# Attention rewritten to work on head pairs, with softmax normalised before the transpose and the value product written directly in feature-major layout

A Trainium2 kernel in Tile, reviewed for correctness before it was run.

## The reference

~~~python
import jax
import jax.numpy as jnp
from jax import lax
import numpy as np
D_MODEL = 1024
BATCH = 1
SEQ = 256
DEPTH = 1
N_HEADS = 16
HEAD_DIM = D_MODEL // N_HEADS
ATTN_WIDTH = N_HEADS * HEAD_DIM
CONV_CHANNELS = D_MODEL
CONV_WIDTH = 31
MOBA_BLOCK = 256
MOBA_TOPK = 3
Q_CHUNK = 32
D_FF = 2816
EPS = 1e-6
NEG_INF = -1e30
IN_COLS = 2 * CONV_CHANNELS + 3 * ATTN_WIDTH + 2 * D_MODEL
SPLITS = (
    CONV_CHANNELS,
    2 * CONV_CHANNELS,
    2 * CONV_CHANNELS + ATTN_WIDTH,
    2 * CONV_CHANNELS + 2 * ATTN_WIDTH,
    2 * CONV_CHANNELS + 3 * ATTN_WIDTH,
    2 * CONV_CHANNELS + 3 * ATTN_WIDTH + D_MODEL,
)
kernel_name = 'hybrid_conformer_conv_moba_block'
def rms_norm(x, g):
    xf = x.astype(jnp.float32)
    y = xf * lax.rsqrt(jnp.mean(xf * xf, axis=-1, keepdims=True) + EPS)
    return (y * g.astype(jnp.float32)).astype(x.dtype)
def layer_norm(x, g, b):
    xf = x.astype(jnp.float32)
    mu = jnp.mean(xf, axis=-1, keepdims=True)
    var = jnp.mean(jnp.square(xf - mu), axis=-1, keepdims=True)
    y = (xf - mu) * lax.rsqrt(var + EPS)
    return (y * g.astype(jnp.float32) + b.astype(jnp.float32)).astype(x.dtype)
def swiglu(h, w_gate, w_up, w_down):
    return (jax.nn.silu(h @ w_gate) * (h @ w_up)) @ w_down
def causal_depthwise_conv(u, w, b):
    y = lax.conv_general_dilated(
        u, w[:, None, :], window_strides=(1,), padding=[(CONV_WIDTH - 1, 0)],
        dimension_numbers=('NWC', 'WIO', 'NWC'), feature_group_count=u.shape[-1])
    return y + b
def moba_attention(q, k, v):
    b, s, h, d = q.shape
    s_pad = -(-s // MOBA_BLOCK) * MOBA_BLOCK
    nb = s_pad // MOBA_BLOCK
    topk = min(MOBA_TOPK, nb)
    pad = ((0, 0), (0, s_pad - s), (0, 0), (0, 0))
    q, k, v = [jnp.pad(t, pad).transpose(0, 2, 1, 3) for t in (q, k, v)]
    kb = k.reshape(b, h, nb, MOBA_BLOCK, d)
    vb = v.reshape(b, h, nb, MOBA_BLOCK, d)
    k_mean = jnp.mean(kb.astype(jnp.float32), axis=3)
    gate = jnp.einsum('bhsd,bhnd->bhsn', q.astype(jnp.float32), k_mean)
    q_blk = jnp.arange(s_pad) // MOBA_BLOCK
    fully_past = jnp.arange(nb)[None, :] < q_blk[:, None]
    gate = jnp.where(fully_past, gate, -jnp.inf)
    _, sel = lax.top_k(gate, topk)
    sel_valid = sel < q_blk[:, None]
    n_chunks = s_pad // Q_CHUNK
    scale = d ** -0.5
    bi = jnp.arange(b)[:, None, None, None]
    hi = jnp.arange(h)[None, :, None, None]
    def to_chunks(t):
        return jnp.moveaxis(t.reshape(b, h, n_chunks, Q_CHUNK, *t.shape[3:]), 2, 0)
    def step(args):
        c, q_c, sel_c, valid_c = args
        q0 = c * Q_CHUNK
        own = q0 // MOBA_BLOCK
        k_own = lax.dynamic_index_in_dim(kb, own, axis=2, keepdims=False)
        v_own = lax.dynamic_index_in_dim(vb, own, axis=2, keepdims=False)
        q_pos = q0 + jnp.arange(Q_CHUNK)
        k_pos = own * MOBA_BLOCK + jnp.arange(MOBA_BLOCK)
        s_own = jnp.einsum('bhqd,bhkd->bhqk', q_c, k_own).astype(jnp.float32) * scale
        s_own = jnp.where(k_pos[None, :] <= q_pos[:, None], s_own, NEG_INF)
        k_sel = kb[bi, hi, sel_c]
        v_sel = vb[bi, hi, sel_c]
        s_sel = jnp.einsum('bhqd,bhqnkd->bhqnk', q_c, k_sel).astype(jnp.float32) * scale
        s_sel = jnp.where(valid_c[..., None], s_sel, NEG_INF)
        logits = jnp.concatenate([s_own, s_sel.reshape(b, h, Q_CHUNK, topk * MOBA_BLOCK)], axis=-1)
        p = jax.nn.softmax(logits, axis=-1)
        p_own = p[..., :MOBA_BLOCK]
        p_sel = p[..., MOBA_BLOCK:].reshape(b, h, Q_CHUNK, topk, MOBA_BLOCK)
        o = (jnp.einsum('bhqk,bhkd->bhqd', p_own, v_own.astype(jnp.float32))
             + jnp.einsum('bhqnk,bhqnkd->bhqd', p_sel, v_sel.astype(jnp.float32)))
        return o.astype(q_c.dtype)
    out = lax.map(step, (jnp.arange(n_chunks), to_chunks(q), to_chunks(sel), to_chunks(sel_valid)))
    out = out.transpose(1, 0, 3, 2, 4).reshape(b, s_pad, h * d)[:, :s]
    return out
def hybrid_layer(x, ffn1_norm, ffn1_w_gate, ffn1_w_up, ffn1_w_down, mix_norm, w_in,
                 conv_dw, conv_dw_bias, conv_ln_gain, conv_ln_bias, w_conv_proj,
                 q_norm, k_norm, w_attn_proj, w_out,
                 ffn2_norm, ffn2_w_gate, ffn2_w_up, ffn2_w_down):
    b, s, _ = x.shape
    x = x + 0.5 * swiglu(rms_norm(x, ffn1_norm), ffn1_w_gate, ffn1_w_up, ffn1_w_down)
    h = rms_norm(x, mix_norm)
    proj = h @ w_in
    conv_a, conv_b, q, k, v, gate_a, gate_b = jnp.split(proj, SPLITS, axis=-1)
    u = conv_a * jax.nn.sigmoid(conv_b)
    u = causal_depthwise_conv(u, conv_dw, conv_dw_bias)
    u = jax.nn.silu(layer_norm(u, conv_ln_gain, conv_ln_bias))
    y_a = u @ w_conv_proj
    q = rms_norm(q.reshape(b, s, N_HEADS, HEAD_DIM), q_norm)
    k = rms_norm(k.reshape(b, s, N_HEADS, HEAD_DIM), k_norm)
    v = v.reshape(b, s, N_HEADS, HEAD_DIM)
    y_b = moba_attention(q, k, v) @ w_attn_proj
    mixed = jax.nn.sigmoid(gate_a) * y_a + jax.nn.sigmoid(gate_b) * y_b
    x = x + mixed @ w_out
    x = x + 0.5 * swiglu(rms_norm(x, ffn2_norm), ffn2_w_gate, ffn2_w_up, ffn2_w_down)
    return x
def setup_inputs(seed: int = 0) -> dict:
    key = jax.random.key(seed)
    ks = jax.random.split(key, 20)
    L = DEPTH
    f32 = jnp.float32
    def normal(k, shape, fan_in):
        return jax.random.normal(k, shape, f32) * (fan_in ** -0.5)
    def gain(k, n):
        return 1.0 + 0.02 * jax.random.normal(k, (L, n), f32)
    def bias(k, n):
        return 0.02 * jax.random.normal(k, (L, n), f32)
    return {
        'x': jax.random.normal(ks[0], (BATCH, SEQ, D_MODEL), f32),
        'ffn1_norm': gain(ks[1], D_MODEL),
        'ffn1_w_gate': normal(ks[2], (L, D_MODEL, D_FF), D_MODEL),
        'ffn1_w_up': normal(ks[3], (L, D_MODEL, D_FF), D_MODEL),
        'ffn1_w_down': normal(ks[4], (L, D_FF, D_MODEL), D_FF),
        'mix_norm': gain(ks[5], D_MODEL),
        'w_in': normal(ks[6], (L, D_MODEL, IN_COLS), D_MODEL),
        'conv_dw': normal(ks[7], (L, CONV_WIDTH, CONV_CHANNELS), CONV_WIDTH),
        'conv_dw_bias': bias(ks[8], CONV_CHANNELS),
        'conv_ln_gain': gain(ks[9], CONV_CHANNELS),
        'conv_ln_bias': bias(ks[10], CONV_CHANNELS),
        'w_conv_proj': normal(ks[11], (L, CONV_CHANNELS, D_MODEL), CONV_CHANNELS),
        'q_norm': gain(ks[12], HEAD_DIM),
        'k_norm': gain(ks[13], HEAD_DIM),
        'w_attn_proj': normal(ks[14], (L, ATTN_WIDTH, D_MODEL), ATTN_WIDTH),
        'w_out': normal(ks[15], (L, D_MODEL, D_MODEL), D_MODEL),
        'ffn2_norm': gain(ks[16], D_MODEL),
        'ffn2_w_gate': normal(ks[17], (L, D_MODEL, D_FF), D_MODEL),
        'ffn2_w_up': normal(ks[18], (L, D_MODEL, D_FF), D_MODEL),
        'ffn2_w_down': normal(ks[19], (L, D_FF, D_MODEL), D_FF),
    }
def reference(x, ffn1_norm, ffn1_w_gate, ffn1_w_up, ffn1_w_down, mix_norm, w_in,
              conv_dw, conv_dw_bias, conv_ln_gain, conv_ln_bias, w_conv_proj,
              q_norm, k_norm, w_attn_proj, w_out,
              ffn2_norm, ffn2_w_gate, ffn2_w_up, ffn2_w_down):
    for i in range(DEPTH):
        x = hybrid_layer(
            x, ffn1_norm[i], ffn1_w_gate[i], ffn1_w_up[i], ffn1_w_down[i], mix_norm[i], w_in[i],
            conv_dw[i], conv_dw_bias[i], conv_ln_gain[i], conv_ln_bias[i], w_conv_proj[i],
            q_norm[i], k_norm[i], w_attn_proj[i], w_out[i],
            ffn2_norm[i], ffn2_w_gate[i], ffn2_w_up[i], ffn2_w_down[i])
    return x
_drawn_inputs = setup_inputs
def setup_inputs(seed=0):
    import zlib
    import numpy as np
    out = dict(_drawn_inputs(seed))
    spreads = {}
    factors = {'ffn1_norm': 6.046,
     'mix_norm': 6.681,
     'conv_dw_bias': 34.64,
     'conv_ln_gain': 170.547,
     'conv_ln_bias': 174.702,
     'q_norm': 24.936,
     'k_norm': 22.616,
     'ffn2_norm': 28.535}
    for name, (base, spread) in spreads.items():
        noise = np.random.default_rng([zlib.crc32(name.encode()), seed]).standard_normal(out[name].shape)
        drawn = base * np.exp(spread * noise) if base else spread * noise
        out[name] = jnp.asarray(drawn.astype(out[name].dtype))
    for name, factor in factors.items():
        out[name] = (out[name] * factor).astype(out[name].dtype)
    return out
~~~

## The kernel before

This version passed the check below.

~~~python
from contextlib import nullcontext
import numpy as np
import concourse.bacc as bacc
import concourse.bass as bass
import concourse.tile as tile
from concourse import mybir
from concourse.bass_utils import run_bass_kernel_spmd
from concourse.masks import make_causal_mask, make_identity
F32 = mybir.dt.float32
F32R = mybir.dt.float32r
AF = mybir.ActivationFunctionType
ALU = mybir.AluOpType
AX = mybir.AxisListType
P = 128
S = 256
D = 1024
KD = D // P
FF = 2816
KF = FF // P
H = 16
HD = 64
TAPS = 31
EPS = 1e-6
NEG = -1e30
CH = 512
C_GM, C_G2, C_QN, C_KN = 0, 8, 16, 17
C_CB, C_LG, C_LB, C_DW = 18, 26, 34, 42
C_ALL = C_DW + KD * TAPS
KP = 2
RAW_BUFS, HI_BUFS, LO_BUFS = 5, 5, 5
B8_BUFS = 13
SIDE = 1.25, 1.5
PUMP = 3, 3.5, 3, 8
WARM = 8
LATER = 2
class Build:
    def __init__(self, nc, tc, io, pools):
        self.nc, self.tc, self.io = nc, tc, io
        self.const, self.wp, self.b8p, self.tmp, self.ps = pools
        self.bg = []
        self.share = 0.0
        self.credit = 0.0
        self.side = 0.0
        self.anchor = None
        self.later = []
    def big(self, name, dt=F32):
        return self.b8p.tile([P, 2048], dt, tag="b8", name=name)
    def acc(self):
        return self.ps.tile([P, CH], F32, tag="acc", name="acc", bufs=3)
    def tr(self):
        return self.ps.tile([P, CH], F32, tag="tr", name="tr", bufs=3)
    def pump(self, n=1):
        self.credit += n
        with self.tc.issue_after(self.anchor.ins) if self.anchor else nullcontext():
            while self.credit >= 1 and self.bg:
                try:
                    next(self.bg[0])
                    self.credit -= 1
                except StopIteration:
                    self.bg.pop(0)
        if not self.bg:
            self.credit = 0
    def drain(self):
        while self.bg:
            self.pump(1000)
    def flush(self):
        todo, self.later = self.later, []
        for f in todo:
            f()
    def split(self, raw, hi, lo, pool_lo):
        nc = self.nc
        nc.scalar.copy(hi, raw)
        eng = nc.gpsimd if pool_lo else nc.vector
        ins = eng.tensor_tensor(lo, raw, hi.bitcast(F32), ALU.subtract)
        if not pool_lo:
            self.anchor = ins
    def gemm(self, w, c, n, kt, ah, al, pump=0, pool=0.0, first=False, split_k=None,
             side=None, before=None):
        nc = self.nc
        acc = [self.acc(), self.acc()]
        k0 = 0
        npiece = 0
        sizes = list(split_k) if split_k else []
        while sum(sizes) < kt:
            sizes.append(min(KP, kt - sum(sizes)))
        for kp in sizes:
            ahead = before(k0) if before is not None else None
            raw = self.wp.tile([P, KP * CH], F32, tag="raw", name="raw", bufs=RAW_BUFS)
            hi = self.wp.tile([P, KP * CH], F32R, tag="hi", name="hi", bufs=HI_BUFS)
            lo = self.wp.tile([P, KP * CH], F32R, tag="lo", name="lo", bufs=LO_BUFS)
            with self.tc.issue_after(ahead.ins) if ahead else nullcontext():
                self.last_dma = nc.sync.dma_start(
                    raw[:, : kp * n].rearrange("p (k n) -> p k n", n=n), w(c, k0, kp)
                )
            step = 1 if first else 2
            for s in range(0, kp, step):
                e = min(s + step, kp)
                self.share += pool
                pool_lo = self.share >= 1.0
                if pool_lo:
                    self.share -= 1.0
                self.split(
                    raw[:, s * n : e * n], hi[:, s * n : e * n], lo[:, s * n : e * n], pool_lo
                )
            for t in range(2):
                o = acc[t][:, :n]
                for j in range(kp):
                    k = k0 + j
                    wh, wl = hi[:, j * n : (j + 1) * n], lo[:, j * n : (j + 1) * n]
                    st, sp = k == 0, k == kt - 1
                    nc.tensor.matmul(o, ah(k, t), wh, start=st, stop=False)
                    nc.tensor.matmul(o, ah(k, t), wl, start=False, stop=False)
                    nc.tensor.matmul(o, al(k, t), wh, start=False, stop=sp)
            k0 += kp
            npiece += 1
            if npiece == LATER:
                self.flush()
            if side is not None:
                self.side += side[1]
                while self.side >= 1:
                    self.side -= 1
                    next(side[0], None)
            self.pump(pump)
        return acc
    def rsqrt_mean(self, ss, n, width):
        nc = self.nc
        ms = self.tmp.tile([P, width], F32, tag=f"ms{width}", name="ms", bufs=2)
        nc.vector.tensor_scalar(ms, ss, 1.0 / n, EPS, ALU.mult, ALU.add)
        r = self.tmp.tile([P, width], F32, tag=f"rs{width}", name="rs", bufs=4)
        nc.gpsimd.tensor_tensor(r, ms, self.neghalf[:, :width], ALU.pow)
        return r
    def sum_squares(self, x, ss, t, c):
        junk = self.tmp.tile([P, CH], F32, tag="junk", name="junk", bufs=2)
        self.nc.scalar.activation(
            junk, x[:, t * D + c * CH : t * D + (c + 1) * CH], AF.Square,
            accum_out=ss[:, c * 2 + t : c * 2 + t + 1],
        )
    def rms(self, ss):
        s2 = self.tmp.tile([P, 2], F32, tag="ss2", name="ss2", bufs=2)
        self.nc.vector.tensor_tensor(s2, ss[:, 0:2], ss[:, 2:4], ALU.add)
        return self.rsqrt_mean(s2, D, 2)
    def to_T(self, src, hi, lo, k0, gain=None):
        nc = self.nc
        ps = self.tr()
        for j in range(2):
            for t in range(2):
                nc.tensor.transpose(
                    ps[:, j * S + t * P : j * S + (t + 1) * P], src(t, j), self.ident
                )
        return self.split_T(ps, hi, lo, k0, 2, gain)
    def split_T(self, ps, hi, lo, k0, nk, gain):
        nc = self.nc
        if gain is None:
            h = hi[:, k0 * S : (k0 + nk) * S]
            ins = nc.scalar.copy(h, ps[:, : nk * S])
            nc.vector.tensor_tensor(
                lo[:, k0 * S : (k0 + nk) * S], ps[:, : nk * S], h.bitcast(F32), ALU.subtract
            )
            return ins
        for j in range(nk):
            g = self.cst[:, gain + k0 + j : gain + k0 + j + 1]
            h = hi[:, (k0 + j) * S : (k0 + j + 1) * S]
            p = ps[:, j * S : (j + 1) * S]
            nc.scalar.activation(h, p, AF.Copy, scale=g)
            nc.vector.scalar_tensor_tensor(
                lo[:, (k0 + j) * S : (k0 + j + 1) * S], p, g, h.bitcast(F32),
                ALU.mult, ALU.subtract,
            )
    @staticmethod
    def parts(hi, lo):
        def ap(x):
            if isinstance(x, list):
                return lambda k, t: x[k // 8][:, (k % 8) * S + t * P : (k % 8) * S + (t + 1) * P]
            return lambda k, t: x[:, k * S + t * P : k * S + (t + 1) * P]
        return ap(hi), ap(lo)
    def ffn(self, wgu, wd, hT, rstd_of, x, emit, tail=None, before=None, after=None):
        nc = self.nc
        ah, al = self.parts(*hT)
        aTh = [self.big(f"aTh{i}", F32R) for i in range(3)]
        aTl = [self.big(f"aTl{i}", F32R) for i in range(3)]
        c = 0
        widths = [CH] * (FF // CH) + ([FF % CH] if FF % CH else [])
        off = 0
        rstd = None
        for i, n in enumerate(widths):
            last = i == len(widths) - 1
            if not last:
                if before is not None and i == 0:
                    g = self.gemm(
                        wgu, c, n, KD, ah, al, first=True, split_k=(1, 1), before=before
                    )
                else:
                    g = self.gemm(wgu, c, n, KD, ah, al)
                c += 1
                if rstd is None:
                    rstd = rstd_of()
                sg = []
                for t in range(2):
                    s = self.tmp.tile([P, CH], F32, tag="sg", name="sg", bufs=3)
                    nc.scalar.activation(
                        s[:, :n], g[t][:, :n], AF.Silu, scale=rstd[:, t : t + 1]
                    )
                    sg.append(s)
                u = self.gemm(wgu, c, n, KD, ah, al)
                c += 1
                if i == 0 and after is not None:
                    after()
                up = [u[t][:, :n] for t in range(2)]
            else:
                g = self.gemm(wgu, c, 2 * n, KD, ah, al)
                c += 1
                sg = []
                for t in range(2):
                    s = self.tmp.tile([P, CH], F32, tag="sg", name="sg", bufs=3)
                    nc.scalar.activation(
                        s[:, :n], g[t][:, :n], AF.Silu, scale=rstd[:, t : t + 1]
                    )
                    sg.append(s)
                up = [g[t][:, n : 2 * n] for t in range(2)]
            av = []
            for t in range(2):
                a = self.tmp.tile([P, CH], F32, tag="av", name="av", bufs=3)
                nc.vector.scalar_tensor_tensor(
                    a[:, :n], up[t], rstd[:, t : t + 1], sg[t][:, :n], ALU.mult, ALU.mult
                )
                av.append(a)
            def transp(av=av, off=off, n=n):
                for j in range(0, n // P, 2):
                    k = off // P + j
                    self.to_T(
                        lambda t, q: av[t][:, (j + q) * P : (j + q + 1) * P],
                        aTh[k // 8], aTl[k // 8], k % 8,
                    )
            self.later.append(transp)
            off += n
        dh, dl = self.parts(aTh, aTl)
        for c in range(D // CH):
            acc = self.gemm(wd, c, CH, KF, dh, dl)
            for t in range(2):
                emit(t, c, acc[t])
            if tail:
                tail(c)
    def residual_T(self, x_new, ss, hi, lo, gain):
        def transp(c):
            for j in (0, 2):
                self.to_T(
                    lambda t, q: x_new[:, t * D + c * CH + (j + q) * P : t * D + c * CH + (j + q + 1) * P],
                    hi, lo, c * 4 + j, gain,
                )
            for t in range(2):
                self.sum_squares(x_new, ss, t, c)
        def tail(c):
            self.later.append(lambda: transp(c))
        return tail
    def conv(self, uT, tiles):
        nc = self.nc
        cst = self.cst
        for c0 in tiles:
            accs = [self.ps.tile([P, S], F32, tag="cv", name="cv", bufs=2) for _ in range(2)]
            for j in range(TAPS - 1, -1, -1):
                sh = TAPS - 1 - j
                for q in range(2):
                    c = c0 + q
                    w = cst[:, C_DW + c * TAPS + j : C_DW + c * TAPS + j + 1]
                    o = accs[q][:, sh:]
                    i = uT[c][:, : S - sh]
                    if sh == 0:
                        nc.vector.tensor_scalar(
                            o, i, w, cst[:, C_CB + c : C_CB + c + 1], ALU.mult, ALU.add
                        )
                    else:
                        nc.vector.scalar_tensor_tensor(o, i, w, o, ALU.mult, ALU.add)
                yield 1
            for q in range(2):
                nc.scalar.copy(uT[c0 + q], accs[q])
    def conv_norm(self, yT, ynat):
        nc = self.nc
        for t in range(2):
            for c0 in range(0, KD, 4):
                ps = self.tr()
                for q in range(4):
                    nc.tensor.transpose(
                        ps[:, q * P : (q + 1) * P], yT[c0 + q][:, t * P : (t + 1) * P], self.ident
                    )
                nc.scalar.copy(ynat[:, t * D + c0 * P : t * D + (c0 + 4) * P], ps)
                yield 1
            st = self.tmp.tile([P, 2, 6], F32, tag="bst", name="bst", bufs=2)
            for c in range(2):
                nc.vector.bn_stats(st[:, c, :], ynat[:, t * D + c * CH : t * D + (c + 1) * CH])
            mv = self.tmp.tile([P, 2], F32, tag="mv", name="mv", bufs=2)
            nc.vector.bn_aggr(mv, st)
            r = self.rsqrt_mean(mv[:, 1:2], 1, 1)
            yield 1
            for c in range(2):
                y = ynat[:, t * D + c * CH : t * D + (c + 1) * CH]
                nc.vector.tensor_scalar(y, y, mv[:, 0:1], r, ALU.subtract, ALU.mult)
            yield 1
    def conv_act(self, ynat, hi, lo, after):
        nc = self.nc
        cst = self.cst
        for c in range(0, KD, 2):
            ps = self.tr()
            for q in range(2):
                for t in range(2):
                    nc.tensor.transpose(
                        ps[:, q * S + t * P : q * S + (t + 1) * P],
                        ynat[:, t * D + (c + q) * P : t * D + (c + q + 1) * P], self.ident,
                    )
            z = self.tmp.tile([P, CH], F32, tag="junk", name="z", bufs=2)
            with self.tc.issue_after(after.ins):
                for q in range(2):
                    nc.scalar.activation(
                        z[:, q * S : (q + 1) * S], ps[:, q * S : (q + 1) * S], AF.Silu,
                        bias=cst[:, C_LB + c + q : C_LB + c + q + 1],
                        scale=cst[:, C_LG + c + q : C_LG + c + q + 1],
                    )
            h = hi[:, c * S : (c + 2) * S]
            nc.scalar.copy(h, z)
            nc.vector.tensor_tensor(lo[:, c * S : (c + 2) * S], z, h.bitcast(F32), ALU.subtract)
    def head_norm(self, acc, rstd, c, dst, gain):
        nc = self.nc
        xs = []
        for t in range(2):
            r1 = rstd[:, t : t + 1]
            x = self.tmp.tile([P, CH], F32, tag="sg", name="hx", bufs=3)
            nc.scalar.activation(x, acc[t], AF.Copy, scale=r1)
            sq = self.tmp.tile([P, CH], F32, tag="junk", name="hsq", bufs=2)
            nc.scalar.activation(sq, acc[t], AF.Square, scale=r1)
            ss = self.tmp.tile([P, 8], F32, tag="hss", name="hss", bufs=2)
            nc.vector.tensor_reduce(
                ss, sq.rearrange("p (h d) -> p h d", d=HD), AX.X, ALU.add
            )
            r = self.rsqrt_mean(ss, HD, 8)
            xn = self.tmp.tile([P, CH], F32, tag="av", name="hxn", bufs=3)
            nc.vector.tensor_tensor(
                xn.rearrange("p (h d) -> p h d", d=HD),
                x.rearrange("p (h d) -> p h d", d=HD),
                r.unsqueeze(2).to_broadcast((P, 8, HD)), ALU.mult,
            )
            xs.append(xn)
        def transp():
            for j in (0, 2):
                ps = self.tr()
                for q in range(2):
                    for t in range(2):
                        nc.tensor.transpose(
                            ps[:, q * S + t * P : q * S + (t + 1) * P],
                            xs[t][:, (j + q) * P : (j + q + 1) * P], self.ident,
                        )
                k = c * 4 + j
                nc.scalar.activation(
                    dst[:, k * S : (k + 2) * S], ps, AF.Copy, scale=self.cst[:, gain : gain + 1]
                )
        self.later.append(transp)
    def attention(self, qT, kT, v, oh, ol):
        nc = self.nc
        scale = HD ** -0.5
        sums = {}
        probs = {}
        def score(h):
            b, r = h // 2, slice((h % 2) * HD, (h % 2 + 1) * HD)
            sums[h] = self.tmp.tile([P, 2], F32, tag="sums", name="sums", bufs=3)
            ps = self.tr()
            for t in range(2):
                nc.tensor.matmul(
                    ps[:, t * P : t * P + (t + 1) * P],
                    qT[r, b * S + t * P : b * S + (t + 1) * P],
                    kT[r, b * S : b * S + (t + 1) * P],
                    start=True, stop=True,
                )
            pr = self.tmp.tile([P, 3 * P], F32, tag="pr", name="pr", bufs=3)
            mx = self.tmp.tile([P, 2], F32, tag="mx", name="mx", bufs=3)
            nb = self.tmp.tile([P, 2], F32, tag="nb", name="nb", bufs=3)
            for t in range(2):
                sl = slice(t * P, t * P + (t + 1) * P)
                nc.vector.tensor_tensor_reduce(
                    pr[:, sl], ps[:, sl], self.mask[:, (1 - t) * P :], 1.0, NEG,
                    ALU.add, ALU.max, mx[:, t : t + 1],
                )
            self.anchor = nc.vector.tensor_scalar(nb, mx, -scale, None, ALU.mult)
            for t in range(2):
                sl = slice(t * P, t * P + (t + 1) * P)
                nc.scalar.activation(
                    pr[:, sl], pr[:, sl], AF.Exp, bias=nb[:, t : t + 1], scale=scale,
                    accum_out=sums[h][:, t : t + 1],
                )
            probs[h] = pr
        def value(h):
            pr = probs.pop(h)
            g = h // 4
            ps = self.tr()
            for i in range(3):
                nc.tensor.transpose(
                    ps[:, i * P : (i + 1) * P], pr[:, i * P : (i + 1) * P], self.ident
                )
            pT = self.tmp.tile([P, 3 * P], F32, tag="pT", name="pT", bufs=2)
            nc.scalar.copy(pT, ps[:, : 3 * P])
            if h % 4 == 0:
                self.on = self.tmp.tile([P, CH], F32, tag="on", name="on", bufs=2)
            on = self.on
            for t in range(2):
                o = ps[:, 3 * P + t * HD : 3 * P + (t + 1) * HD]
                for kt in range(t + 1):
                    nc.tensor.matmul(
                        o, pT[:, (t + kt) * P : (t + kt + 1) * P],
                        v[:, kt * D + h * HD : kt * D + (h + 1) * HD],
                        start=kt == 0, stop=kt == t,
                    )
            rs = self.tmp.tile([P, 2], F32, tag="rsum", name="rsum", bufs=2)
            nc.vector.reciprocal(rs, sums.pop(h))
            nc.vector.tensor_tensor(
                on.rearrange("p (t h d) -> p t h d", t=2, d=HD)[:, :, h % 4, :],
                ps[:, 3 * P :].rearrange("p (t d) -> p t d", d=HD),
                rs.unsqueeze(2).to_broadcast((P, 2, HD)), ALU.mult,
            )
            if h % 4 == 3:
                self.last_att = self.to_T(
                    lambda t, q: on[:, t * S + q * P : t * S + (q + 1) * P], oh, ol, g * 2
                )
        for h in range(H + 1):
            if h < H:
                score(h)
                yield 1
            if h > 0:
                value(h - 1)
                yield 1
    def run(self):
        nc, tc, io = self.nc, self.tc, self.io
        cst = self.cst = self.const.tile([P, C_ALL], F32, name="cst")
        x = self.big("x")
        xT = self.big("xT")
        hTh, hTl = self.big("hTh", F32R), self.big("hTl", F32R)
        def w_of(name, kt, n_of=lambda c: CH, off_of=None):
            t = io[name]
            def f(c, k0, kp):
                n = n_of(c)
                base = c * P * kt * CH
                a = t[base : base + P * kt * n].rearrange("(p k n) -> p k n", p=P, n=n)
                return a[:, k0 : k0 + kp, :]
            return f
        warm = self.const.tile([P, 1], F32, name="warm")
        nc.vector.memset(warm, 0.0)
        nc.scalar.activation(warm, warm, AF.Silu)
        idle = self.const.tile([P, P], F32, name="idle")
        nc.vector.memset(idle, 0.0)
        wps = self.tr()
        for _ in range(WARM):
            nc.tensor.matmul(wps[:, :P], idle, idle, start=True, stop=True)
        xT_d = io["xT"]
        sq = self.big("sq")
        self.ones = self.const.tile([P, 2], F32, name="ones")
        nc.vector.memset(self.ones, 1.0)
        def start(k0):
            if k0 == 0:
                dma = nc.sync.dma_start(x0, io["x0"])
                ks = (0,)
            elif k0 == 1:
                dma = nc.sync.dma_start(xT[:, S : 2 * S], xT_d[:, S : 2 * S])
                ks = (1,)
            else:
                sl = slice(k0 * S, (k0 + 2) * S)
                dma = nc.sync.dma_start(xT[:, sl], xT_d[:, sl])
                ks = (k0, k0 + 1)
            for j in ks:
                g = x0[:, j : j + 1]
                sl = slice(j * S, (j + 1) * S)
                src = xT[:, sl] if j else x0[:, KD:]
                nc.gpsimd.tensor_tensor(sq[:, sl], src, src, ALU.mult)
                if j:
                    nc.gpsimd.tensor_tensor(sq[:, :S], sq[:, :S], sq[:, sl], ALU.add)
                nc.scalar.activation(hTh[:, sl], src, AF.Copy, scale=g)
                nc.vector.scalar_tensor_tensor(
                    hTl[:, sl], src, g, hTh[:, sl].bitcast(F32), ALU.mult, ALU.subtract
                )
            return dma
        x0 = self.const.tile([P, KD + S], F32, name="x0")
        self.neghalf = self.const.tile([P, 8], F32, name="neghalf")
        nc.gpsimd.memset(self.neghalf, -0.5)
        self.ident = self.const.tile([P, P], F32, name="ident")
        make_identity(nc, self.ident)
        self.mask = self.const.tile([P, 2 * P], F32, name="mask")
        nc.gpsimd.memset(self.mask, 0.0)
        make_causal_mask(nc, self.mask[:, P:], mask_val=NEG)
        def ss_tile(name):
            return self.tmp.tile([P, 4], F32, tag="ss", name=name, bufs=2)
        def rstd_x():
            sums = self.tr()
            for t in range(2):
                nc.tensor.matmul(
                    sums[:, t : t + 1], sq[:, t * P : (t + 1) * P], self.ones[:, :1],
                    start=True, stop=True,
                )
            return self.rsqrt_mean(sums[:, :2], D, 2)
        def load_rest():
            with tc.issue_after(self.last_dma.ins):
                nc.sync.dma_start(cst, io["cst"])
                nc.sync.dma_start(
                    x.rearrange("p (t d) -> p t d", t=2),
                    io["x"].rearrange("(t p) d -> p t d", p=P),
                )
        x1 = self.big("x1")
        h1h, h1l = self.big("h1h", F32R), self.big("h1l", F32R)
        ss1 = ss_tile("ss1")
        def emit_into(dst, src):
            def emit(t, c, acc):
                sl = slice(t * D + c * CH, t * D + (c + 1) * CH)
                nc.vector.scalar_tensor_tensor(
                    dst[:, sl], acc, 0.5, src[:, sl], ALU.mult, ALU.add
                )
            return emit
        self.ffn(
            w_of("w1gu", KD), w_of("w1d", KF), (hTh, hTl), rstd_x, x, emit_into(x1, x),
            self.residual_T(x1, ss1, h1h, h1l, C_GM), before=start, after=load_rest,
        )
        w_in = w_of("w_in", KD)
        mh, ml = self.parts(h1h, h1l)
        uT = [self.const.tile([P, S], F32, name=f"uT{c}") for c in range(KD)]
        rstd = None
        ynat = self.big("ynat")
        for c in range(2):
            b = self.gemm(w_in, 2 * c, CH, KD, mh, ml, pump=PUMP[0], pool=0.75)
            if rstd is None:
                rstd = self.rms(ss1)
            sg = []
            for t in range(2):
                s = self.tmp.tile([P, CH], F32, tag="sg", name="sb", bufs=3)
                nc.scalar.activation(s, b[t], AF.Sigmoid, scale=rstd[:, t : t + 1])
                sg.append(s)
            a = self.gemm(w_in, 2 * c + 1, CH, KD, mh, ml, pump=PUMP[0], pool=0.75)
            un = []
            for t in range(2):
                u = self.tmp.tile([P, CH], F32, tag="av", name="un", bufs=3)
                nc.vector.scalar_tensor_tensor(
                    u, a[t], rstd[:, t : t + 1], sg[t], ALU.mult, ALU.mult
                )
                un.append(u)
            def transp(c=c, un=un):
                for j in (0, 2):
                    ps = self.tr()
                    for q in range(2):
                        for t in range(2):
                            nc.tensor.transpose(
                                ps[:, q * S + t * P : q * S + (t + 1) * P],
                                un[t][:, (j + q) * P : (j + q + 1) * P], self.ident,
                            )
                    for q in range(2):
                        nc.scalar.copy(uT[c * 4 + j + q], ps[:, q * S : (q + 1) * S])
                self.bg.append(self.conv(uT, (c * 4, c * 4 + 2)))
            self.later.append(transp)
        self.later.append(lambda: self.bg.append(self.conv_norm(uT, ynat)))
        qT, kT, v = self.big("qT"), self.big("kT"), self.big("v")
        oh, ol = self.big("oh", F32R), self.big("ol", F32R)
        att = self.attention(qT, kT, v, oh, ol)
        cn = 4
        for c in range(2):
            side = (att, SIDE[0]) if c else None
            for dst, gain in ((kT, C_KN), (qT, C_QN)):
                acc = self.gemm(w_in, cn, CH, KD, mh, ml, pump=PUMP[1], pool=0.75, side=side)
                cn += 1
                self.head_norm(acc, rstd, c, dst, gain)
            acc = self.gemm(w_in, cn, CH, KD, mh, ml, pump=PUMP[1], pool=0.75, side=side)
            cn += 1
            for t in range(2):
                nc.scalar.activation(
                    v[:, t * D + c * CH : t * D + (c + 1) * CH], acc[t], AF.Copy,
                    scale=rstd[:, t : t + 1],
                )
        gates = []
        for g in range(2):
            dst = self.big(f"gate{g}")
            gates.append(dst)
            for c in range(2):
                acc = self.gemm(
                    w_in, cn, CH, KD, mh, ml, pump=PUMP[2], pool=0.75, side=(att, SIDE[1])
                )
                cn += 1
                for t in range(2):
                    nc.scalar.activation(
                        dst[:, t * D + c * CH : t * D + (c + 1) * CH], acc[t], AF.Copy,
                        scale=rstd[:, t : t + 1],
                    )
        for _ in att:
            pass
        u2h, u2l = self.big("u2h", F32R), self.big("u2l", F32R)
        gb, ga = gates
        ph, pl = self.parts(oh, ol)
        wb = w_of("w_attn", KD)
        with tc.issue_after(self.last_att.ins):
            for g in (gb, ga):
                for i in range(4):
                    sl = slice(i * CH, (i + 1) * CH)
                    last = nc.scalar.activation(g[:, sl], g[:, sl], AF.Sigmoid)
        for c in range(2):
            acc = self.gemm(wb, c, CH, KD, ph, pl, pump=PUMP[3])
            if c:
                self.drain()
                self.conv_act(ynat, u2h, u2l, last)
            for t in range(2):
                sl = slice(t * D + c * CH, t * D + (c + 1) * CH)
                nc.vector.tensor_tensor(gb[:, sl], acc[t], gb[:, sl], ALU.mult)
        mTh, mTl = self.big("mTh", F32R), self.big("mTl", F32R)
        ph, pl = self.parts(u2h, u2l)
        wa = w_of("w_conv", KD)
        for c in range(2):
            acc = self.gemm(wa, c, CH, KD, ph, pl)
            for t in range(2):
                sl = slice(t * D + c * CH, t * D + (c + 1) * CH)
                nc.vector.tensor_tensor(ga[:, sl], acc[t], ga[:, sl], ALU.mult)
                nc.vector.tensor_tensor(gb[:, sl], ga[:, sl], gb[:, sl], ALU.add)
            def transp(c=c):
                for j in (0, 2):
                    self.to_T(
                        lambda t, q: gb[:, t * D + c * CH + (j + q) * P : t * D + c * CH + (j + q + 1) * P],
                        mTh, mTl, c * 4 + j,
                    )
            self.later.append(transp)
        x2 = self.big("x2")
        h2h, h2l = self.big("h2h", F32R), self.big("h2l", F32R)
        ss2 = ss_tile("ss2t")
        tail = self.residual_T(x2, ss2, h2h, h2l, C_G2)
        ph, pl = self.parts(mTh, mTl)
        wo = w_of("w_out", KD)
        for c in range(2):
            acc = self.gemm(wo, c, CH, KD, ph, pl)
            for t in range(2):
                sl = slice(t * D + c * CH, t * D + (c + 1) * CH)
                nc.vector.tensor_tensor(x2[:, sl], acc[t], x1[:, sl], ALU.add)
            tail(c)
        out = io["out"]
        def emit_out(t, c, acc):
            sl = slice(t * D + c * CH, t * D + (c + 1) * CH)
            o = self.tmp.tile([P, CH], F32, tag="sg", name="ot", bufs=3)
            for i in range(2):
                h = slice(i * S, (i + 1) * S)
                xs = x2[:, t * D + c * CH + i * S : t * D + c * CH + (i + 1) * S]
                nc.vector.scalar_tensor_tensor(o[:, h], acc[:, h], 0.5, xs, ALU.mult, ALU.add)
                nc.sync.dma_start(
                    out[t * P : (t + 1) * P, c * CH + i * S : c * CH + (i + 1) * S], o[:, h]
                )
        self.ffn(
            w_of("w2gu", KD), w_of("w2d", KF), (h2h, h2l), lambda: self.rms(ss2), x2, emit_out
        )
def _pack(cols, kt):
    return np.concatenate(
        [c.reshape(kt, P, c.shape[1]).transpose(1, 0, 2).reshape(-1) for c in cols]
    )
def _chunks(w):
    return [w[:, i : i + CH] for i in range(0, w.shape[1], CH)]
def _gate_up(g, u):
    cols = []
    for i in range(0, FF - FF % CH, CH):
        cols += [g[:, i : i + CH], u[:, i : i + CH]]
    r = FF - FF % CH
    cols.append(np.concatenate([g[:, r:], u[:, r:]], axis=1))
    return _pack(cols, KD)
def kernel(x, ffn1_norm, ffn1_w_gate, ffn1_w_up, ffn1_w_down, mix_norm, w_in,
           conv_dw, conv_dw_bias, conv_ln_gain, conv_ln_bias, w_conv_proj,
           q_norm, k_norm, w_attn_proj, w_out,
           ffn2_norm, ffn2_w_gate, ffn2_w_up, ffn2_w_down):
    x2d = np.asarray(x).reshape(S, D)
    def feat(v):
        return np.asarray(v).reshape(KD, P).T
    def head(v):
        return np.concatenate([np.asarray(v).reshape(HD)] * 2)[:, None]
    dw = np.asarray(conv_dw)[0].reshape(TAPS, KD, P).transpose(2, 1, 0).reshape(P, KD * TAPS)
    cst = np.ascontiguousarray(np.concatenate(
        [feat(mix_norm), feat(ffn2_norm), head(q_norm), head(k_norm),
         feat(conv_dw_bias), feat(conv_ln_gain), feat(conv_ln_bias), dw], axis=1))
    xT = np.ascontiguousarray(x2d.T.reshape(KD, P, S).transpose(1, 0, 2).reshape(P, KD * S))
    wi = np.asarray(w_in)[0]
    sec = [wi[:, i * D : (i + 1) * D] for i in range(7)]
    ca, cb, q, k, v, ga, gb = [_chunks(s) for s in sec]
    order = [cb[0], ca[0], cb[1], ca[1], k[0], q[0], v[0], k[1], q[1], v[1], *gb, *ga]
    data = {
        "x": np.ascontiguousarray(x2d),
        "x0": np.ascontiguousarray(np.concatenate([feat(ffn1_norm), xT[:, :S]], axis=1)),
        "xT": xT,
        "cst": cst,
        "w1gu": _gate_up(np.asarray(ffn1_w_gate)[0], np.asarray(ffn1_w_up)[0]),
        "w1d": _pack(_chunks(np.asarray(ffn1_w_down)[0]), KF),
        "w_in": _pack(order, KD),
        "w_conv": _pack(_chunks(np.asarray(w_conv_proj)[0]), KD),
        "w_attn": _pack(_chunks(np.asarray(w_attn_proj)[0]), KD),
        "w_out": _pack(_chunks(np.asarray(w_out)[0]), KD),
        "w2gu": _gate_up(np.asarray(ffn2_w_gate)[0], np.asarray(ffn2_w_up)[0]),
        "w2d": _pack(_chunks(np.asarray(ffn2_w_down)[0]), KF),
    }
    nc = bacc.Bacc("TRN2", target_bir_lowering=False, num_devices=1)
    io = {n: nc.dram_tensor(n, a.shape, F32, kind="ExternalInput").ap() for n, a in data.items()}
    io["out"] = nc.dram_tensor("out", (S, D), F32, kind="ExternalOutput").ap()
    with tile.TileContext(nc, schedule_with_timeline_sim=True) as tc:
        with (
            tc.tile_pool(name="const", bufs=1) as const,
            tc.tile_pool(name="wp", bufs=1) as wp,
            tc.tile_pool(name="b8p", bufs=B8_BUFS) as b8p,
            tc.tile_pool(name="tmp", bufs=2) as tmp,
            tc.tile_pool(name="ps", bufs=1, space=bass.MemoryType.PSUM) as ps,
        ):
            Build(nc, tc, io, (const, wp, b8p, tmp, ps)).run()
    res = run_bass_kernel_spmd(nc, [data], core_ids=[0])
    return res.results[0]["out"].reshape(1, S, D)
~~~

## The change

The attention generator now handles two heads per step, so that one 128-row feature block of `oh`/`ol` comes from each pair. The probabilities are scaled by the reciprocal row sum on ScalarE and transposed in `flip`. They are then used as the moving operand against `v`, so the product lands in PSUM already transposed, with head q on partitions `q*HD:(q+1)*HD`. This removes the `on` staging tile, its normalising multiply and the later `to_T` transposes. The steps are still interleaved with the projection GEMMs through the existing `side` mechanism.

~~~diff
--- before.py
+++ after.py
@@ -354,76 +354,88 @@
         self.later.append(transp)
     def attention(self, qT, kT, v, oh, ol):
         nc = self.nc
         scale = HD ** -0.5
-        sums = {}
-        probs = {}
-        def score(h):
-            b, r = h // 2, slice((h % 2) * HD, (h % 2 + 1) * HD)
-            sums[h] = self.tmp.tile([P, 2], F32, tag="sums", name="sums", bufs=3)
+        state = {}
+        def blk(q, t):
+            o = q * 3 * P + t * P
+            return slice(o, o + (t + 1) * P)
+        def score(b):
+            ps = [self.tr(), self.tr()]
+            for t in range(2):
+                for q in range(2):
+                    r = slice(q * HD, (q + 1) * HD)
+                    nc.tensor.matmul(
+                        ps[q][:, t * P : t * P + (t + 1) * P],
+                        qT[r, b * S + t * P : b * S + (t + 1) * P],
+                        kT[r, b * S : b * S + (t + 1) * P],
+                        start=True, stop=True,
+                    )
+            pr = self.tmp.tile([P, 6 * P], F32, tag="pr", name="pr", bufs=2)
+            mx = self.tmp.tile([P, 4], F32, tag="mx", name="mx", bufs=2)
+            nb = self.tmp.tile([P, 4], F32, tag="nb", name="nb", bufs=2)
+            sums = self.tmp.tile([P, 4], F32, tag="sums", name="sums", bufs=2)
+            for q in range(2):
+                for t in range(2):
+                    i = q * 2 + t
+                    nc.vector.tensor_tensor_reduce(
+                        pr[:, blk(q, t)], ps[q][:, t * P : t * P + (t + 1) * P],
+                        self.mask[:, (1 - t) * P :], 1.0, NEG,
+                        ALU.add, ALU.max, mx[:, i : i + 1],
+                    )
+            self.anchor = nc.vector.tensor_scalar(nb, mx, -scale, None, ALU.mult)
+            for q in range(2):
+                for t in range(2):
+                    i = q * 2 + t
+                    nc.scalar.activation(
+                        pr[:, blk(q, t)], pr[:, blk(q, t)], AF.Exp, bias=nb[:, i : i + 1],
+                        scale=scale, accum_out=sums[:, i : i + 1],
+                    )
+            rs = self.tmp.tile([P, 4], F32, tag="rsum", name="rsum", bufs=2)
+            nc.vector.reciprocal(rs, sums)
+            for q in range(2):
+                for t in range(2):
+                    i = q * 2 + t
+                    nc.scalar.activation(
+                        pr[:, blk(q, t)], pr[:, blk(q, t)], AF.Copy, scale=rs[:, i : i + 1]
+                    )
+            state[b] = pr
+        def flip(b):
+            pr = state[b]
+            pT = self.tmp.tile([P, 6 * P], F32, tag="pT", name="pT", bufs=2)
+            for q in range(2):
+                ps = self.tr()
+                for i in range(3):
+                    o = (q * 3 + i) * P
+                    nc.tensor.transpose(
+                        ps[:, i * P : (i + 1) * P], pr[:, o : o + P], self.ident
+                    )
+                nc.scalar.copy(pT[:, q * 3 * P : (q + 1) * 3 * P], ps[:, : 3 * P])
+            state[b] = pT
+        def value(b):
+            pT = state.pop(b)
             ps = self.tr()
-            for t in range(2):
-                nc.tensor.matmul(
-                    ps[:, t * P : t * P + (t + 1) * P],
-                    qT[r, b * S + t * P : b * S + (t + 1) * P],
-                    kT[r, b * S : b * S + (t + 1) * P],
-                    start=True, stop=True,
-                )
-            pr = self.tmp.tile([P, 3 * P], F32, tag="pr", name="pr", bufs=3)
-            mx = self.tmp.tile([P, 2], F32, tag="mx", name="mx", bufs=3)
-            nb = self.tmp.tile([P, 2], F32, tag="nb", name="nb", bufs=3)
-            for t in range(2):
-                sl = slice(t * P, t * P + (t + 1) * P)
-                nc.vector.tensor_tensor_reduce(
-                    pr[:, sl], ps[:, sl], self.mask[:, (1 - t) * P :], 1.0, NEG,
-                    ALU.add, ALU.max, mx[:, t : t + 1],
-                )
-            self.anchor = nc.vector.tensor_scalar(nb, mx, -scale, None, ALU.mult)
-            for t in range(2):
-                sl = slice(t * P, t * P + (t + 1) * P)
-                nc.scalar.activation(
-                    pr[:, sl], pr[:, sl], AF.Exp, bias=nb[:, t : t + 1], scale=scale,
-                    accum_out=sums[h][:, t : t + 1],
-                )
-            probs[h] = pr
-        def value(h):
-            pr = probs.pop(h)
-            g = h // 4
-            ps = self.tr()
-            for i in range(3):
-                nc.tensor.transpose(
-                    ps[:, i * P : (i + 1) * P], pr[:, i * P : (i + 1) * P], self.ident
-                )
-            pT = self.tmp.tile([P, 3 * P], F32, tag="pT", name="pT", bufs=2)
-            nc.scalar.copy(pT, ps[:, : 3 * P])
-            if h % 4 == 0:
-                self.on = self.tmp.tile([P, CH], F32, tag="on", name="on", bufs=2)
-            on = self.on
-            for t in range(2):
-                o = ps[:, 3 * P + t * HD : 3 * P + (t + 1) * HD]
-                for kt in range(t + 1):
+            for kt in range(2):
+                for q in range(2):
+                    h = b * 2 + q
+                    o = q * 3 * P + kt * 2 * P
+                    n = (2 - kt) * P
                     nc.tensor.matmul(
-                        o, pT[:, (t + kt) * P : (t + kt + 1) * P],
+                        ps[q * HD : (q + 1) * HD, kt * P : S],
                         v[:, kt * D + h * HD : kt * D + (h + 1) * HD],
-                        start=kt == 0, stop=kt == t,
-                    )
-            rs = self.tmp.tile([P, 2], F32, tag="rsum", name="rsum", bufs=2)
-            nc.vector.reciprocal(rs, sums.pop(h))
-            nc.vector.tensor_tensor(
-                on.rearrange("p (t h d) -> p t h d", t=2, d=HD)[:, :, h % 4, :],
-                ps[:, 3 * P :].rearrange("p (t d) -> p t d", d=HD),
-                rs.unsqueeze(2).to_broadcast((P, 2, HD)), ALU.mult,
-            )
-            if h % 4 == 3:
-                self.last_att = self.to_T(
-                    lambda t, q: on[:, t * S + q * P : t * S + (q + 1) * P], oh, ol, g * 2
-                )
-        for h in range(H + 1):
-            if h < H:
-                score(h)
+                        pT[:, o : o + n],
+                        start=kt == 0, stop=kt == 1, skip_group_check=True,
+                    )
+            self.last_att = self.split_T(ps, oh, ol, b, 1, None)
+        NB = H // 2
+        for b in range(NB + 1):
+            if b < NB:
+                score(b)
                 yield 1
-            if h > 0:
-                value(h - 1)
+            if b > 0:
+                flip(b - 1)
+                yield 1
+                value(b - 1)
                 yield 1
     def run(self):
         nc, tc, io = self.nc, self.tc, self.io
         cst = self.cst = self.const.tile([P, C_ALL], F32, name="cst")
~~~

## The check

The check is the build for the chip, then a run in the instruction-level simulator with its race detector on. The run must end, and the outputs must be finite and agree with the reference within bounds. The ways it can end:

A. it passes
B. a data race: two accesses to the same memory (SBUF, PSUM or DRAM) that nothing orders, a PSUM bank conflict among them
C. a semaphore race: a wait that different increments can meet, or an increment or clear that is not ordered with a wait and can change what the wait sees
D. deadlock or hang: instructions wait on each other for ever, whether the build finds the cycle, the simulator stops, or the run times out
E. NaN or inf turns up in an output or on the way
F. wrong values: finite, but they differ from the reference by more than the check allows
G. a read of memory that was never written or still holds another tile's data, or an access out of bounds
H. the build refuses the kernel: no space, an operand or instruction that the hardware rules do not allow, or a check of the builder such as low-precision accumulation
I. the chip stops the program with an error

## The review, before the run

**Trace order against the GEMMs (least trusted).** The generator is advanced inside `gemm` by `next(side[0], None)`. What is available to each step therefore depends on the step count, and `SIDE = 1.25, 1.5` and `LATER = 2` are unchanged.

- With `KD = 8` and `KP = 2` each GEMM has four pieces. At 1.25 per piece they run 1, 1, 1 and 2 steps, five per GEMM with nothing carried over.
- Attention starts in the c=1 pass: k takes steps 1–5, q takes 6–10, v takes 11–15.
- Before the change, `score(h)` was step 2h. Head 8, the first to need c=1 columns, came at step 16, in the first gate GEMM.
- Now the order is score0, score1, flip0, value0, score2, flip1, value1, score3, flip2, value2, score4. So `score(4)` is step 11, run after piece 1 of the v GEMM.

`score(4)` reads `qT[r, b * S + t * P : ...]` with b=4, columns 1024–1279. Those columns are written only by the c=1 q `transp`, where k = 4 gives `dst[:, 4*S : 6*S]`. `head_norm` queues that closure with `self.later.append(transp)` after the q GEMM. It is run by `if npiece == LATER: self.flush()` in the v GEMM, at piece 2. Step 11 belongs to piece 1, so the read is traced before its producer.

Tile derives dependencies from trace order. It sees no earlier write of these columns, and makes the later write wait for the read. No race or deadlock follows; the matmul simply reads what the slot holds.

What the slot holds: `qT` is about the sixteenth `b8` tile to be first written. Before it come xT, sq, hTh, hTl, x, six aT tiles, x1, h1h, h1l and kT. There are 13 slots, so qT very probably sits in a recycled one. Every plausible predecessor wrote columns 1024–1279; even aTh2 fills 1536 columns. The bytes belong to an earlier tile, which the simulator refuses to read. A virgin slot would make it a read of memory that was never written instead.

Neighbouring steps are in order. kT block 4 was flushed in piece 2 of the q GEMM. `score(5)` is step 14, after the q flush. `value(3)` at step 13 uses c=0 columns of `v`, and `value(4)` is step 16, after the c=1 `v` copy.

**PSUM accumulation in `value`.** The kt=0 matmul starts columns 0–255, and kt=1 adds to 128–255. The two heads' starts fall on quadrants 0–1 and 2–3. The Trainium skill's "PSUM — Partial Sum Buffer" page gives a start's clearing as bank by written quadrants, so q=1's start does not disturb q=0. `skip_group_check=True` covers the uneven group.

**Column tiling.** M=64 output at partition 64 is a legal column tile. It is new here for fp32, so a small builder risk remains.

**Layouts.** `blk` gives 0–127, 128–383, 384–511 and 512–767. In `flip`, block i is (t,kt) = (0,0), (1,0), (1,1). In `value`, `o = q*384 + kt*256` selects the right blocks. Partition `q*64+d` of block b is feature `b*128+q*64+d`, as the projection expects.

**Slots.** `pr` of pair b−2 is released by `flip(b-2)`, traced before `score(b)`. `pT` of b−2 is released by `value(b-2)`. `mx`, `nb`, `sums` and `rsum` live within one `score`. `score` holds two of three `tr` banks, which later DVE reads free. Safe.

**Space.** `pr` and `pT` take 12288 bytes against 11776 for the old `pr`, `pT` and `on`. The total is about 205.5 KiB against about 208 usable. PSUM stays at 3+3+2 banks.

**Ordering.** `last_att` is still a ScalarE copy, from the last pair, so the sigmoid `issue_after` holds.

**Numerics.** Normalising before the product is equivalent, and the row maximum is subtracted.

Chances: A 2, B 2, C 1, D 1, E 8, F 4, G 75, H 6, I 1.
Forecast: G

## The result

The version read memory that it had not written, or went out of bounds.

~~~text
RuntimeError: Attempt to read data for sbuf tensor qT_1945 (id: 328) accessed memory that's potentially conflicting with
  - hTh_73 (line 47, 
~~~

## The repair

A later version passed the same check. Against the failing version:

~~~diff
--- before.py
+++ after.py
@@ -29,7 +29,7 @@
 KP = 2
 RAW_BUFS, HI_BUFS, LO_BUFS = 5, 5, 5
 B8_BUFS = 13
-SIDE = 1.25, 1.5
+SIDE = 1.0, 1.0
 PUMP = 3, 3.5, 3, 8
 WARM = 8
 LATER = 2
~~~

## Why

**The fault.** The change rewrote the order of steps in the `attention` generator but left the rate at which it is advanced, `SIDE = 1.25, 1.5`, as it was. The rewrite moved the first read of the second half of `qT` to a place in the code before its write.

**Rate.** Each GEMM over `w_in` has `KD = 8` and `KP = 2`, so four pieces. Every piece runs `self.side += side[1]` and one `next(side[0], None)` per whole unit. At 1.25 the four pieces advance 1, 1, 1 and 2 steps, with nothing left over. In the `c == 1` pass the k GEMM takes steps 1–5, the q GEMM 6–10 and the v GEMM 11–15.

**Order of steps.** The new loop yields after `score(b)`, `flip(b - 1)` and `value(b - 1)`. The steps are score 0; score 1, flip 0, value 0; score 2, flip 1, value 1; score 3, flip 2, value 2; score 4. So `score(4)` is step 11, the first piece of the v GEMM.

**What it reads.** `score(4)` uses `qT[r, b * S + t * P : b * S + (t + 1) * P]`, which over both values of t is columns 1024–1279. Their writer is the `transp` closure of `head_norm` for `c == 1`, where `k = c * 4 + j` starts at 4. It is queued by `self.later.append(transp)` after the q GEMM and run by `if npiece == LATER: self.flush()`, which is piece 2 of the v GEMM. The read belongs to piece 1, so it comes first in code order, and Tile has no write to make it wait for.

**The message.** `qT` already holds its slot, because the `c == 0` half was written earlier. The other half of that slot still holds the previous tile's data. The tool names `qT_1945` and, first in its list of potentially conflicting tiles, `hTh_73`. `hTh` was filled over all 2048 columns by `start` in the first FFN, columns 1024–1279 included.

**Why the old kernel passed.** There `score(h)` for h ≥ 1 was step 2h. Head 8, the first to need these columns, was step 16, in the first gate GEMM and after the flush.

**The repair.** `SIDE = 1.0, 1.0` advances one step per piece. The k GEMM takes steps 1–4, the q GEMM 5–8 and the v GEMM 9–12. `score(4)` is now in piece 3 of the v GEMM. The flush in piece 2 has put the write before it, so Tile sees a true dependency. This cures the fault by restoring producer before consumer; it does not silence the check. The order rests on a step count, though, and no line enforces it.

For this read the first number is the one that matters. The second applies to the gate GEMMs, by which time the code has issued all writes of `kT`, `qT` and `v`, so reads of them there follow their writes at any rate. `SIDE = 1.0, 1.5` would also put this read after its write (not run).

**Not settled.** The printed message is cut off and gives neither the instruction nor the columns. That it is `score(4)` follows from the count, in which no other read of `qT` precedes its write.

## On a chip

On a chip the matmuls of `score(4)` would take old `hTh` bytes as the queries of heads 8 and 9, so those heads would get wrong scores and the output would be wrong, probably with no error raised. This rests on the code and the tile named in the message; no chip run is shown.

## The review in hindsight

The forecast of G was right, for the right cause. The deciding step was counting generator steps against GEMM pieces: "So `score(4)` is step 11, run after piece 1 of the v GEMM." Setting that beside `if npiece == LATER: self.flush()` showed the read traced one piece before the write.

The review then asked what the slot held. It noted that `qT` comes after more `b8` tiles than there are slots, and concluded "The bytes belong to an earlier tile, which the simulator refuses to read." The message confirms this by naming `hTh_73`, one of the predecessors it listed. It also explained why the old step order had been safe, which ties the fault to the change.

No real flaw bears on the result. The small builder risk noted for column tiling, and the accumulation in `value` that the review judged sound, did not bear on this failure, and the repair left those lines untouched and passed.

## What to carry to other kernels

When a generator is interleaved with other work by a rate, a change to its number or order of yields is a change to the schedule, even if the rate line is untouched. Recount at which step each consumer first reads each half of a buffer, and at which piece the deferred closure that writes it is flushed. Tile orders conflicting accesses by the order in which the code issues them, so a read traced before its write gets no wait for that write and sees what the slot held before. A buffer filled in halves needs the count for the later half, because its slot is already held from the first write on.
